# A change to a kernel

A Trainium2 kernel in raw Bass. Each change is traced through the code before it is run; then its result is given, and at the end why.

## The inputs

From the reference program:

~~~python
D_MODEL = 1024
BATCH = 1
SEQ = 512
DEPTH = 1
CHUNK = 64
EPS = 1e-6
A_HEADS = 8
A_HEAD_DIM = 64
A_WIDTH = A_HEADS * A_HEAD_DIM
A_LEFT_CHUNKS = 8
A_MAX_REL = 128
B_HEADS = 8
B_KEY_DIM = 64
B_VAL_DIM = 64
B_KWIDTH = B_HEADS * B_KEY_DIM
B_VWIDTH = B_HEADS * B_VAL_DIM
C_HEADS = 8
C_Q_RANK = 256
C_KV_RANK = 128
C_NOPE = 64
C_ROPE = 32
C_V = 64
C_WIDTH = C_HEADS * C_V
C_QBLOCK = 128
ROPE_BASE = 10000.0
N_BRANCH = 3
BRANCH_WIDTH = 512
D_FF = 4 * D_MODEL
IN_SPLIT_SIZES = (A_WIDTH, A_WIDTH, A_WIDTH,
                  B_KWIDTH, B_KWIDTH, B_VWIDTH, B_VWIDTH,
                  C_Q_RANK, C_KV_RANK, C_ROPE,
                  N_BRANCH * D_MODEL)
IN_COLS = sum(IN_SPLIT_SIZES)
DEPTH_2 = 2
Q_BLOCK = 128
N_MIXERS = 2
SB_HEADS = 16
SB_HEAD_DIM = D_MODEL // SB_HEADS
DIFF_HEADS = 8
DIFF_HEAD_DIM = D_MODEL // (2 * DIFF_HEADS)
DIFF_V_DIM = 2 * DIFF_HEAD_DIM
ROPE_THETA = 500000.0
ROT_DIM = DIFF_HEAD_DIM // 4
D_FF_2 = -(-8 * D_MODEL // (3 * 256)) * 256
def setup_inputs(seed=0):
    out = dict(first_inputs(seed))
    for name, value in second_inputs(seed + 1).items():
        if name != "x":
            out[name + "_2"] = value
    return out
def setup_inputs(seed=0):
    import zlib
    import numpy as np
    out = dict(_drawn_inputs(seed))
    spreads = {}
    factors = {'rel_bias': 3.809,
     'mla_q_norm_g': 8.0,
     'mla_kv_norm_g': 7.627,
     'attn_norm_2': 3.023,
     'q_norm_2': 8.0,
     'k_norm_2': 8.0,
     'lambda_q1_2': 4.648,
     'lambda_k1_2': 3.596,
     'lambda_q2_2': 3.644,
     'lambda_k2_2': 8.0,
     'sub_norm_2': 28.834,
     'ffn_norm_2': 3.21}
    for name, (base, spread) in spreads.items():
        noise = np.random.default_rng([zlib.crc32(name.encode()), seed]).standard_normal(out[name].shape)
        drawn = base * np.exp(spread * noise) if base else spread * noise
        out[name] = __import__('jax').numpy.asarray(drawn.astype(out[name].dtype))
    for name, factor in factors.items():
        out[name] = (out[name] * factor).astype(out[name].dtype)
    return out
~~~

## The kernel

This version passes the check below. Parts that the changes do not touch are left out, as marked.

~~~python
from contextlib import ExitStack
import numpy as np
import concourse.bass as bass
from concourse import mybir
ALU = mybir.AluOpType
ACT = mybir.ActivationFunctionType
F32 = mybir.dt.float32
F32R = mybir.dt.float32r
U32 = mybir.dt.uint32
I32 = mybir.dt.int32
AX = mybir.AxisListType.X
P = 128
# ... lines 13 to 28 left out
def const_array():
# ... lines 30 to 33 left out
    def put(n, v):
        c[:, CX[n]:CX[n] + v.shape[1]] = v
    put("ident", a == b)
    put("onesD", np.full((P, P), 1.0 / D))
    put("bd64", same / 64.0)
    put("ones128", np.full((P, P), 1.0 / 128))
    for lv in range(1, 7):
# ... lines 41 to 43 left out
        put(f"M{lv}", pairs.reshape(P, -1, 2, half)[:, :, 1, :].reshape(P, 32))
    put("M0", a % 64 == b[:, 0:64])
    put("AQ", -1.0 * (same & (a <= b)))
    put("AK", -1.0 * (same & (a > b)))
# ... lines 48 to 102 left out
                products, rest = t
                yield products, []
                if not ahead:
                    yield [], rest
                    rest = []
        owed += ratio
        while s and (owed >= 1 or not m):
            owed -= 1
            t = next(side, None)
            s = t is not None
            if s:
                yield t, rest
                rest = []
        yield [], rest
class Unit:
    def __init__(self, kind, w, k0, nk, c0, ncol, src, ev, **arg):
        self.kind, self.w, self.k0, self.nk, self.c0, self.ncol = kind, w, k0, nk, c0, ncol
        self.src, self.ev, self.arg = src, ev, arg
        self.n = ncol // P if kind == "rows" else 4
        self.chunks, self.banks = [], []
        self.done, self.act, self.dve, self.scaled = ([0] * self.n for _ in range(4))
        self.sig = self.tile = 0
    def keys(self):
        name, idx = self.w
        if self.kind == "rows":
            return [(name, idx, self.k0, self.nk, self.c0, self.ncol)]
        return [(name, idx, 2 * i, 2, self.c0, self.ncol) for i in range(4)]
    def end(self):
        return self.done[-1]
    def halved(self, j):
        return self.arg.get("halves") and j == self.n - 1
    def half_bank(self, j, half):
        return (self.banks[j], 4)[half]
def rows(w, k0, nk, c0, ncol, src, ev, **arg):
    return Unit("rows", w, k0, nk, c0, ncol, src, ev, **arg)
def cols(w, c0, ncol, src, ev, **arg):
    return Unit("cols", w, 0, 8, c0, ncol, src, ev, **arg)
PRODUCTS = (("A12", "B21"), ("A11", "B11"), ("A22", "T4"), ("S1", "T1"), ("S2", "T2"), ("S4", "B22"), ("S3", "T3"))
WEIGHT_PART = {n: i for i, n in enumerate(("A11", "A12", "A22", "A21", "S1", "S2", "S4", "S3"))}
TOKEN_SUMS = ("T1", "T2", "T3", "T4")
TOKEN_PARTS = {"B21": (4, 0), "B11": (0, 0), "B22": (4, 1)}
TOKEN_ORDER = ("B21", "B11", "B22")
class Seven:
    kind = "win"
    def __init__(self, w, c0, norm, stage, ev, **arg):
        self.w, self.c0, self.norm, self.stage, self.ev, self.arg = w, c0, norm, stage, ev, arg
        self.v = self.group = 0
# ... lines 150 to 155 stand in the diff
        i = (3 * self.group + role if self.ev != "relu2" else self.group) % 4
        return 2 * i, 2 * i + 1
class Attn:
    def __init__(self, name, heads, item0, X, TB, P1, PT):
        self.name, self.nt, self.item0 = name, 4 * heads, item0
        self.X, self.TB, self.P1, self.PT = X, TB, P1, PT
        self.e, self.w, self.t, self.o = 1, 2, 4, 5
    def i(self, i):
        return self.item0 + i + 1
    def pair(self, p):
        return self.item0 // 8 + p + 1
    def where(self, i):
        return i // 8, i % 8 // 2, i % 2
    def to(self, i):
        return self.PT[i // 8 % len(self.PT)][i % 2]
    def ends(self, n):
        return n // 8 if n % 8 == 7 and 0 <= n < self.nt else None
ATTN = {
    "A": Attn("A", 8, 0, (4, 5, 0, 1), (6,), (0, 1, 2, 3), (("F7", "F5"), ("F8", "F1"))),
    "C0": Attn("C0", 4, 32, (4, 5, 0), (6, 1), (4, 5, 6, 7), (("F7", "F2"),)),
    "C1": Attn("C1", 4, 48, (4, 5, 0), (6, 1), (4, 5, 6, 7), (("F7", "F2"),)),
}
class Diff:
    def __init__(self, g):
        self.g, self.P2, self.P1 = g, ((0, 1, 2), (0, 1, 2, 3))[g], ((3, 4), (4, 5))[g]
        self.PT = (("F8",) * 4, ("F8", "F0") * 2)[g]
    def X(self, i):
        return 0 if self.g and i and i % 2 == 0 else 4
    def late(self, i):
        return self.g == 0 or i == 1
    def ms(self, h):
        return 5 if self.g == 0 and h == 3 else 6
    def i(self, i):
        return 16 * self.g + i + 1
    def h(self, h):
        return 4 * self.g + h + 1
    def since(self, n, k):
        for h in range(4):
            if n == 4 * h + 7 + k + (h < 3):
                return h
DIFF = (Diff(0), Diff(1))
C_BANKS = (5, 0, 4)
C_HEADS = (("F1", "F3"), ("F4", "F0"))
SB_X, SB_T, SB_O = (4, 6), (6, 4), (0, 1)
GAIN_OF = ("mix", "ffn", "both", "ffn0", "attn1", "ffn1")
H_OF_NORM = (0, 2, 3, 4, 5, 6)
NORM_OF_H = {e: v for v, e in enumerate(H_OF_NORM)}
# ... lines 203 to 206 left out
class Plan:
# ... lines 208 to 226 left out
    def low(self):
# ... lines 228 to 239 left out
    def place(self, u):
        while len(u.banks) < u.n:
            u.banks.append(self.banks[self.turn % len(self.banks)])
            self.turn += 1
    def lead(self, units, a, b):
        for u in units:
            self.place(u)
            for j in range(u.n):
                rest = self.due()
                if b == u.nk:
                    first = self.split(units[0].chunks[0] + 2)
                    rest = first + self.ready(u, j) + (self.low() if j else []) + rest
                else:
                    rest = self.low() + rest
# ... lines 254 to 279 left out
    def dense(self, units, more=None, crossed=False, hold=0):
# ... lines 281 to 294 left out
        for u, piece in order:
            tick, extra = self.low() + self.due(), (more or {}).get(n, [])
# ... lines 297 to 300 left out
            self.place(u)
# ... lines 302 to 316 left out
            if u.kind == "cols" and piece[2] == 8:
                if piece[0] == 3:
                    tick.append(("ev", u))
                    if u.ev == "dq":
                        self.heads(u)
                tick += self.split(u.chunks[piece[0]] + 2)
            yield [("mm", u, *piece)], tick
        rest = self.due(True)
        if rest:
            yield [], rest
    def seven(self, u, k):
        first, i = [], u.product(k)
        if k in (2, 5):
            first.append(("wc", u, {2: 1, 5: 2}[k]))
        if k == 5:
            self.defer(1, "wc", u, 3)
        if k in (1, 4):
            first.append(("wcp", u, {1: 1, 4: 2}[k]))
        if i + 3 < 7 * (u.last + 1):
            first.append(("wo_hi", i + 3))
        if i + 2 < 7 * (u.last + 1):
            first.append(("wo_lo", i + 2))
        if k == 6 and u.v + 2 <= u.last:
            first += [("wq", self.wins[u.v + 2]), ("ws", self.wins[u.v + 2])]
        if k == 6:
            self.defer(1, "wc", u, 4)
            if u.ev == "gate":
                self.defer(1, "wsig", u, 0)
                self.defer(2, "wsig", u, 1)
                self.defer(3, "wf", u, 0)
                self.defer(4, "wf", u, 1)
            else:
                for t in range(2):
                    self.defer(1 + t, "wf", u, t)
                    self.defer(1 + t, "wf_hi", u, t)
                    self.defer(2 + t, "wf_lo", u, t)
        return first
    def preparation(self, v, stage, wins, tick):
        more, w = {}, wins[0].v
        last_up = self.last_up[stage]
        def put(n, *step):
            more.setdefault(n, []).append(step)
        put(tick + 3, "wq", wins[0])
        for m in range(8):
            put((13, 14, 15, 17, 18, 19, 21, 22)[m], "hn", v, stage, m)
        put(14, "ws", wins[0])
# ... lines 363 to 378 stand in the diff
        return more
    def run(self, ticks):
        for t in ticks:
            for part in t:
                self.steps.extend(part)
    def attn(self, a):
        for n in range(a.nt + a.o + 2):
            yield [("at", a, n)]
    def diff(self, d):
        for n in range(23):
            yield ([("df_soft", d, n - 1)] if d.g and 1 <= n < 17 else []) + [("df", d, n)]
            h = d.since(n, 1)
            if h is not None:
                yield [("df_norm", d, h)]
            if d.g == 0 and n < 16:
                yield [("df_soft", d, n)]
    def sb(self, g):
        for s in range(15):
            yield [("sb", g, s)]
    def hgrn(self):
        for _ in range(2):
            yield []
        for p in range(4):
            yield [("h_turn", p)]
        for tt in range(4):
            yield [("h_decay", tt)] + {2: [("h_sum", 0)], 3: [("h_part", 0, 1)]}.get(tt, [])
        exps = [(p, lv) for p in range(4) for lv in (1, 2, 3, 7, 4, 5, 6)]
        ends = []
        yield [("h_zero",), ("h_part", 0, 2), ("h_exp", *exps.pop(0))]
        yield [("h_weigh", 0, 1), ("h_part", 0, 3), ("h_exp", *exps.pop(0))]
        weigh = [(0, 2)]
        for p in range(4):
            for lv in range(8):
                tick = [("h_weigh", *w) for w in weigh]
                weigh = []
                part = {1: (p, 4), 2: (p, 5), 3: (p, 6), 4: (p + 1, 1), 5: (p + 1, 2), 7: (p + 1, 3)}.get(lv)
                if part is not None and part[0] < 4:
                    tick.append(("h_part", *part))
                if lv == 3 and p < 3:
                    tick.append(("h_sum", p + 1))
                if ends:
                    tick.append(ends.pop(0))
                if lv < 7:
                    tick.append(("h_score", p, lv))
                    if lv == 2:
                        tick.append(("h_state", p))
# ... lines 425 to 450 left out
        yield [("c_rope",)]
        yield from steps(0)
        second, a = steps(1), ATTN["C0"]
        for i, tick in enumerate(self.attn(a)):
            yield tick + (second.pop(0) if i >= a.nt else [])
        yield from second
        yield from self.attn(ATTN["C1"])
    @property
    def gates(self):
        return [u for u in self.wins if u.ev == "gate"]
    def gate_up(self, n, y):
        out = []
        for m in range(0, 8, 2):
            gates = [rows(("w_in", 0), 0, 8, 4000 + n * 1024 + (m + j) * P, P, ("h", 0), "gate", at=n * 8 + m + j)
                     for j in range(2)]
            up = rows(("w_branch", n), 0, 4, m * P, 256, (y, 0), "up", n=n, m=m, gates=gates)
            self.ups += [(up, 0), (up, 1)]
            out += gates + [up]
        return out
    def out(self, w, k0, nk, src, norm=None, **arg):
        ncol = 1024 // nk
        return [rows(w, k0, nk, c0, ncol, src, "out", m=c0 // P, norm=norm, **arg) for c0 in range(0, D, ncol)]
    def make(self):
        win, win2a, win2b = ("w_in", 0), ("w_in_2", 0), ("w_in_2", 1)
        h0, h1 = ("h", 0), ("merged", 1)
        uA = [rows(win, 0, 8, j * P, P, h0, "qcopy", to="F0", j=j) for j in range(4)]
        uA += [rows(win, 0, 8, 512 + j * P, P, h0, "kcopy", to="F2", j=j) for j in range(4)]
        uA += [cols(win, 1024, 512, h0, "vcopy", to="F3")]
        uB = [rows(win, 0, 8, 1536 + j * P, P, h0, "bq", j=j, wk=4 + j) for j in range(4)]
        uB += [rows(win, 0, 8, 3072 + j * P, P, h0, "bg", j=j, wk=4 + j) for j in range(4)]
        uF = [cols(win, 2048, 512, h0, "bf"), cols(win, 2560, 512, h0, "vcopy", to="F0")]
        uGA = self.gate_up(0, "yA")
        uC = [cols(win, 3584, 416, h0, "c")]
        uGB = self.gate_up(1, "yB")
        uGC = self.gate_up(2, "yC")
        uO = self.out(("w_out", 0), 0, 8, h1, norm=1, add=True)
        ff1, ff2a, ff2b = [], [], []
        tile, self.f_tile = 0, []
        self.wins, self.last_up, self.sequence = [], [], []
        for c in range(8):
            self.f_tile.append(tile)
            up = [rows(("w_ff1", 0), 0, 8, c * 512 + j * P, P, ("h", 2), "relu2", f=c, j=j, tile=tile + j) for j in range(4)]
            if c > 1:
                up = [Seven(("w_ff1", 0), c * 512 + j * P, 1, 0, "relu2", f=c, j=j, tile=tile + j) for j in (0, 2)]
            ff1.append((up, self.out(("w_ff2", 0), 4 * c, 4, ("f", c), norm=2 if c == 7 else None)))
            tile += 4
        for idx, ff, e, norm in ((0, ff2a, 4, 4), (1, ff2b, 6, None)):
# ... lines 498 to 509 stand in the diff
                ff.append((up, self.out(("w_down_2", idx), k0, nj, ("f", f), norm=norm if c == 5 else None,
                                        ship=idx == 1 and c == 5)))
                tile += nj
        ff2b[5][1][-1].arg["halves"] = True
        uq, uk, uv, ud = [], [], [], []
        for g in range(2):
            f = ("F0", "F2", "F3") if g == 0 else ("F4", "F6", "F8")
            uq.append([rows(win2a, 0, 8, g * 512 + j * P, P, ("h", 3), "qcopy", to=f[0], j=j) for j in range(4)])
            uk.append([rows(win2a, 0, 8, 1024 + g * 512 + j * P, P, ("h", 3), "kcopy", to=f[1], j=j) for j in range(4)])
            uv.append([cols(win2a, 2048 + g * 512, 512, ("h", 3), "vcopy", to=f[2])])
            q, k, v = ("F1", "F3", "F4") if g == 0 else ("F6", "F2", "F7")
            ud.append([cols(win2b, g * 512, 512, ("h", 5), "dq", raw="F0", to=q, at=2 * g),
                       cols(win2b, 1024 + g * 512, 512, ("h", 5), "dq", raw="F5", to=k, at=2 * g + 1),
                       cols(win2b, 2048 + g * 512, 512, ("h", 5), "vcopy", to=v)])
        uoS = [self.out(("w_out_2", 0), 4 * g, 4, (f"yS{g}", 0), norm=3 if g else None) for g in range(2)]
        uoD = [self.out(("w_out_2", 1), 4 * g, 4, (f"yD{g}", 0), norm=5 if g else None) for g in range(2)]
        self.uA, self.uB, self.uF, self.uGA, self.uC, self.uGB, self.uGC, self.uO = uA, uB, uF, uGA, uC, uGB, uGC, uO
        self.ff1, self.ff2a, self.ff2b, self.uq, self.uk, self.uv, self.ud = ff1, ff2a, ff2b, uq, uk, uv, ud
        self.uoS, self.uoD = uoS, uoD
        def chain(ff):
            out = list(ff[0][0])
            out += [u for u in ff[1][0] if u.kind == "rows"] + ff[0][1] + [u for u in ff[1][0] if u.kind == "win"]
            for c in range(2, len(ff)):
                n = len(ff[c][0]) // 2
                out += ff[c][0][:n] + ff[c - 1][1][:2] + ff[c][0][n:] + ff[c - 1][1][2:]
            return out + ff[-1][1]
        for stage, ff in enumerate((ff1, ff2a, ff2b)):
            own = [u for u in chain(ff) if u.kind == "win"]
            for n, u in enumerate(own):
                u.v, u.group = len(self.wins), n if stage == 0 else n // 2
                self.wins.append(u)
            for u in own:
                u.last, u.others = own[-1].v, own
            for u, after in zip(chain(ff), chain(ff)[1:]):
                if u.kind == "win":
                    self.sequence += [(u, k) for k in range(7) if k not in u.at]
                    for n, (x, k) in enumerate(self.sequence):
                        x.at[k] = n
                    if after.kind == "win":
                        self.sequence[-1:] = [(after, 0), (u, 6)]
                        after.at[0], u.at[6] = len(self.sequence) - 2, len(self.sequence) - 1
            self.last_up.append([u for up, _ in ff for u in up if u.kind == "rows"][-1])
            turn = 0
            for _, outs in ff:
                for u in outs:
                    while len(u.banks) < u.n:
# ... lines 556 to 604 left out
        def gated(v, stage, tick=7):
            more = roots(v, tick=tick)
            for n, steps in self.preparation(v, stage, [u for u in self.wins if u.stage == stage], tick).items():
# ... lines 608 to 713 left out
SEMS = """pos gain con con2 x0 x1 x2 x3 bias xr0 xr1 xr2 xr3 cw out raw0 raw1
# ... lines 715 to 725 left out
    hn t_s t_hi t_lo b_hi b_lo wq0 wq1 w_s wo_hi wo_lo w_mm w_cp w_c w_sig w_f""".split()
class Once:
    def __init__(self, e, S):
        self.e, self.S, self.seen = e, S, {}
# ... lines 730 to 733 left out
class Memory:
    def __init__(self, nc, ctx):
# ... lines 736 to 738 left out
        self.hh, self.hl = sb("hh", 8 * T, F32R), sb("hl", 8 * T, F32R)
# ... lines 740 to 758 left out
        self.ps = ctx.enter_context(nc.psum_tensor("ps", [P, 8 * T], F32))
# ... lines 760 to 817 left out
    def operand(self, i):
        s = i % 4
        if s < 2:
            return [self.wx[:, 1024 * n + 512 * s:1024 * n + 512 * s + 512].rearrange("p (k c) -> p k c", k=4) for n in range(2)]
        cs = slice(256 + 128 * (s - 2), 384 + 128 * (s - 2))
        return [b[:].rearrange("p (k t) -> p k t", k=8)[:, 0:4, cs] for b in (self.hh, self.hl)]
    def weight_part(self, v, name):
        n = WEIGHT_PART[name]
        return self.Q[v % 2][:, 512 * n:512 * n + 512]
# ... lines 827 to 833 left out
    def tokens(self, name):
        if name in TOKEN_PARTS:
            return [self.token_part(b[:], name) for b in (self.hh, self.hl)]
        return [self.token_sum(b, TOKEN_SUMS.index(name)) for b in (self.sums_high, self.sums_low)]
# ... lines 838 to 933 left out
def tensor_program(pe, S, B, plan):
# ... lines 935 to 950 left out
    def mm_rows(u, a, b):
        j, hi, lo = a // u.nk, *B.chunk(u, 0)
# ... lines 953 to 959 left out
        for k in ks:
            at.wait_ge(*src_ready(plan, u.src, k)[0])
            pe.matmul(out, hi[:, k, cs], B.tile(u.src, k)[0], start=k == 0, stop=False)
        at.wait_ge(*(("w_open_lo", u.chunks[0] + 1) if opened else ("w_lo", u.chunks[0] + 1)))
        for k in ks:
            pe.matmul(out, lo[:, k, cs], B.tile(u.src, k)[0], start=False, stop=False)
        for k in ks:
            at.wait_ge(*src_ready(plan, u.src, k)[1])
            last = pe.matmul(out, hi[:, k, cs], B.tile(u.src, k)[1], start=False, stop=k == u.nk - 1)
# ... lines 969 to 971 left out
    def mm_cols(u, i, a, b):
        hi, lo = B.chunk(u, i)
        at.wait_ge("w_hi", u.chunks[i] + 1)
        at.wait_ge("w_lo", u.chunks[i] + 1)
        for n in range(a, b):
            kk, tt = n // 4, n % 4
            k = 2 * i + kk
            if k == 0:
                empty(u.banks[tt])
            out = B.bank[u.banks[tt]][:, 0:u.ncol]
            high, low = src_ready(plan, u.src, k)
            ts = slice(k * T + tt * P, k * T + tt * P + P)
            at.wait_ge(*high)
            pe.matmul(out, B.hh[:, ts], hi[:, kk, :], start=k == 0, stop=False)
            pe.matmul(out, B.hh[:, ts], lo[:, kk, :], start=False, stop=False)
            at.wait_ge(*low)
            last = pe.matmul(out, B.hl[:, ts], hi[:, kk, :], start=False, stop=k == 7)
            if k == 7:
                last.then_inc(S["mm"], 1)
                emptied[u.banks[tt]] = plan.freed(u, tt)
        if b == 8 and i < 3:
            last.then_inc(S["mm"], 1)
    def mm_half(u, a, b):
        j, half, hi, lo = a // u.nk, a % u.nk // 2, *B.chunk(u, 0)
        at.wait_ge("w_hi", u.chunks[0] + 1)
        at.wait_ge("w_lo", u.chunks[0] + 1)
        cs, ts = slice(j * P, (j + 1) * P), slice(256 * half, 256 * half + 256)
        empty(u.half_bank(j, half))
        out = B.bank[u.half_bank(j, half)][:, ts]
        for k in range(u.nk):
            high, low = src_ready(plan, u.src, k)
            at.wait_ge(*high)
            at.wait_ge(*low)
            pe.matmul(out, hi[:, k, cs], B.tile(u.src, k)[0][:, ts], start=k == 0, stop=False)
            pe.matmul(out, lo[:, k, cs], B.tile(u.src, k)[0][:, ts], start=False, stop=False)
            last = pe.matmul(out, hi[:, k, cs], B.tile(u.src, k)[1][:, ts], start=False, stop=k == u.nk - 1)
        last.then_inc(S["mm"], 1)
    def seven(u, k):
        i, (p, q), half = u.product(k), u.banks(), u.v % 2
        if k == 0:
            empty(q)
        elif k == 1:
            empty(p)
        elif k == 2:
            at.wait_ge("w_cp", 2 * u.v + 1)
        elif k == 4:
            at.wait_ge("w_c", 4 * u.v + 1)
        elif k == 5:
            empty(3)
        elif k == 6:
            at.wait_ge("w_c", 4 * u.v + 2)
# ... lines 1023 to 1029 stand in the diff
        for n in range(4):
            pe.matmul(out, hi[:, n, :], high[:, n, :], start=n == 0 and k not in (4, 6), stop=False, skip_group_check=True)
        at.wait_ge("b_lo" if name in TOKEN_ORDER else "t_lo", ready)
        for n in range(4):
            pe.matmul(out, hi[:, n, :], low[:, n, :], start=False, stop=False, skip_group_check=True)
        at.wait_ge("wo_lo", i + 1)
        for n in range(4):
            last = pe.matmul(out, lo[:, n, :], high[:, n, :], start=False, stop=n == 3, skip_group_check=True)
        last.then_inc(S["w_mm"], 1)
        if k == 5:
            emptied[3] = (("w_c", 4 * u.v + 3),)
        elif k == 6:
            emptied[p], emptied[q] = (("w_c", 4 * u.v + 4),), (("w_cp", 2 * u.v + 2),)
    def mm(u, i, a, b):
        if u.kind == "rows" and u.halved(a // u.nk):
            mm_half(u, a, b)
        elif u.kind == "rows":
            mm_rows(u, a, b)
        else:
            mm_cols(u, i, a, b)
    def stat(v):
        bank, ones = empty(7), B.const("onesD")
        at.wait_ge("con", 16)
        at.wait_ge("n_add", 7 * v + 7)
        pe.matmul(bank[:], ones, B.W[0][:], start=True, stop=True).then_inc(S["n_st"], 1)
        emptied[7] = (("n_r", 2 * v + 1),)
        if v == 2:
            bank = empty(6)
            at.wait_ge("fin_add", 7)
            pe.matmul(bank[:], ones, B.fin(0), start=True, stop=True).then_inc(S["fin_st"], 1)
            emptied[6] = (("fin_t", 1),)
    def column(v):
        bank = empty(6)
        at.wait_ge(*root_ready(H_OF_NORM[v]))
        for tt in range(4):
            last = pe.matmul(bank[:, tt:tt + 1], B.W[8][:, tt * P:(tt + 1) * P], ident[:, 0:1], start=True, stop=True)
        last.then_inc(S["n_ct"], 1)
        emptied[6] = (("n_c", COLUMN_OF[v] + 1),)
    def attn_scores(a, i):
        p, qt, hf = a.where(i)
        nk, qs = (qt + 1) * P, slice(qt * P, (qt + 1) * P)
        b = a.X[i % len(a.X)]
        bank = empty(b)
        if a.name == "A":
            for name, n in plan.freed(plan.uA[p], 0) + plan.freed(plan.uA[4 + p], 0):
                at.wait_ge(name, n)
            rr = slice(64 * hf, 64 * hf + 64)
# ... lines 1077 to 1350 left out
def scalar_program(act, S, B, plan, load_table, gains):
# ... lines 1352 to 1365 left out
    def split(n):
# ... lines 1367 to 1370 left out
        act.copy(B.wh[s][:, 0:nk * ncol], B.raw[s][:, 0:nk * ncol]).then_inc(S["w_hi"], 1)
    def open_part(n, i):
        cs = open_columns(i)
        at.wait_ge(f"raw{n}", 16)
        act.copy(B.wh[n][:, cs], B.raw[n][:, cs]).then_inc(S["w_hi" if i else "w_open"], 1)
# ... lines 1376 to 1402 left out
    def merge(m):
        if m >= 4:
            at.wait_ge("mm", plan.uGC[-1].end())
        at.wait_ge("x_add", 8 + m + 1)
        act.copy(B.tile(("merged", 1), m)[0], B.xt(m)).then_inc(S["h_hi"], 1)
    def ev(u, *js):
        if u.ev in ("bq", "bg", "gate", "fgate"):
            return sigmoid(u)
        for j in js or range(u.n):
# ... lines 1412 to 1421 left out
            elif u.ev == "relu2":
                n = u.arg["tile"]
                at.wait_ge("ev_d", u.dve[j])
                if n >= 4:
                    at.wait_ge("f_hi", n - 3)
                    at.wait_ge("f_lo", n - 3)
                act.activation(B.W[4 + n % 4][:], B.W[n % 4][:], ACT.Square).then_inc(S["ev_a"], 1)
                at.wait_ge("ev_a", u.act[j])
                high(u, 4 + n % 4)
            elif u.ev == "fup":
                at.wait_ge("ev_d", u.dve[0])
                high(u, u.arg["wk"])
            elif u.ev == "out" and u.arg["norm"] is not None:
                at.wait_ge("ev_d", u.dve[j])
                normed_high(u.arg["norm"], u.arg["m"] + j)
    def ev_low(u, j):
        squares(u.arg["norm"], u.arg["m"] + j)
    def high(u, w):
        js = slice(u.arg["j"] * T, (u.arg["j"] + 1) * T)
        act.copy(B.pair(("f", u.arg["f"]))[0][:, js], B.W[w][:]).then_inc(S["f_hi"], 1)
    def sigmoid(u):
        bank = B.bank[u.banks[0]]
        if u.ev == "gate":
            w = B.W[u.arg["at"] % 4]
            bank = w
        else:
            w = B.W[u.arg["wk"]]
            if "before" in u.arg:
                at.wait_ge("ev_d", u.arg["before"].dve[0])
                if u.ev == "fgate":
                    at.wait_ge("f_lo", u.arg["before"].arg["tile"] + 1)
        at.wait_ge("ev_s", u.scaled[0])
        act.activation(w[:], bank[:], ACT.Exp, scale=-1.0).then_inc(S["ev_a"], 1)
        if u.ev == "fgate":
            sig2(u)
            sig3(u)
    def sig_tile(u):
        return B.W[u.arg["at"] % 4 if u.ev == "gate" else u.arg["wk"]]
    def sig2(u):
        at.wait_ge("ev_a", u.act[0])
        act.activation(sig_tile(u)[:], sig_tile(u)[:], ACT.Ln, bias=one).then_inc(S["sig"], 1)
    def sig3(u):
        at.wait_ge("sig", u.sig - 1)
        act.activation(sig_tile(u)[:], sig_tile(u)[:], ACT.Exp, scale=-1.0).then_inc(S["sig"], 1)
    def weight_high(i):
        u, k = plan.sequence[i]
        name = PRODUCTS[k][0]
        if i >= 4:
            at.wait_ge("w_mm", i - 3)
        if name[0] == "A":
# ... lines 1472 to 1480 stand in the diff
    def part_high(stage, i, last_up):
        at.wait_ge("hn", 8 * stage + 8)
        at.wait_ge("mm", last_up.end())
        act.copy(B.token_part(B.hh[:], TOKEN_ORDER[i]), B.token_part(B.Q[1][:], TOKEN_ORDER[i])).then_inc(S["b_hi"], 1)
    def seven_sigmoid(u, t):
        to, n = B.W[u.tiles(1)[t]], 3 * (2 * plan.gates.index(u) + t)
        if u.group:
            at.wait_ge("w_f", 2 * (u.v - 2) + 2)
        else:
            at.wait_ge("f_hi", u.others[1].arg["tile"])
            at.wait_ge("f_lo", u.others[1].arg["tile"])
        at.wait_ge("w_c", 4 * u.v + 3 + t)
        act.activation(to[:], B.W[u.tiles()[t]][:], ACT.Exp, scale=-1.0).then_inc(S["w_sig"], 1)
        at.wait_ge("w_sig", n + 1)
        act.activation(to[:], to[:], ACT.Ln, bias=one).then_inc(S["w_sig"], 1)
        at.wait_ge("w_sig", n + 2)
        act.activation(to[:], to[:], ACT.Exp, scale=-1.0).then_inc(S["w_sig"], 1)
    def seven_copy(u, n):
        q = B.bank[u.banks()[1]]
        a, b = (B.W[i] for i in u.tiles(2 if u.ev == "up" else 0))
        if n == 1:
            if u.ev == "up" and u.group:
                at.wait_ge("w_f", 2 * (u.v - 2) + 2)
            else:
                tiles, back = [x.arg["tile"] for x in u.others if "tile" in x.arg], u.group - (4 if u.ev == "relu2" else 2)
                free = tiles[back] + 2 if back >= 0 else tiles[0]
                at.wait_ge("f_hi", free)
                at.wait_ge("f_lo", free)
            at.wait_ge("w_mm", u.product(0) + 1)
            act.copy(a[:, 0:256], q[:, 0:256]).then_inc(S["w_cp"], 1)
        else:
            at.wait_ge("w_mm", u.product(3) + 1)
            act.copy(b[:], q).then_inc(S["w_cp"], 1)
    def seven_high(u, t):
        j = u.arg["j"] + t
        at.wait_ge("w_f", 2 * u.v + t + 1)
        act.copy(B.pair(("f", u.arg["f"]))[0][:, j * T:(j + 1) * T],
                 B.W[u.tiles(2 if u.ev == "up" else 0)[t]][:]).then_inc(S["f_hi"], 1)
    def bf(u, i):
        k = B.f4("F1")
        if i < 2:
            for n in (2 * i, 2 * i + 1):
                at.wait_ge("bf_m", n + 1)
                act.activation(B.W[4 + n][:], B.W[4 + n][:], ACT.Exp, scale=-1.0).then_inc(S["bf_e"], 1)
                at.wait_ge("bf_e", 2 * n + 1)
                act.activation(B.W[4 + n][:], B.W[4 + n][:], ACT.Ln, bias=one).then_inc(S["bf_e"], 1)
        else:
# ... lines 1528 to 1530 left out
    def attn(a, n):
# ... lines 1532 to 1545 left out
        if p is not None:
# ... lines 1547 to 1549 left out
            act.copy(B.R[0][:, ys], B.bank[7][:]).then_inc(S["at_yh"], 1)
    def turned(a, i):
# ... lines 1552 to 1556 left out
        act.copy(dst, src).then_inc(S["at_p"], 1)
    def diff(d, n):
        h = d.since(n, 3)
        if h is not None:
            at.wait_ge("df_y", d.h(h))
            act.copy(B.R[2 * d.g][:, h * T:(h + 1) * T], B.W[7 + h % 2][:]).then_inc(S["df_yh"], 1)
# ... lines 1563 to 1577 left out
    def diff_copy(d, i):
# ... lines 1579 to 1586 left out
        act.copy(B.f4(d.PT[h])[:, 0:qt + 1, qt * P:(qt + 1) * P], src).then_inc(S["df_p"], 1)
# ... lines 1588 to 1596 left out
    def h_sum(p):
# ... lines 1598 to 1603 left out
        act.copy(B.h_sums(p), B.bank[6][:]).then_inc(S["hg_cp"], 1)
# ... lines 1605 to 1622 left out
        act.activation(B.h_parts(), B.h_squares(), ACT.Ln, bias=eps, scale=1.0).then_inc(S["hg_r"], 1)
        at.wait_ge("hg_r", 2 * p + 1)
        act.activation(w, w, ACT.Exp, scale=-0.5).then_inc(S["hg_r"], 1)
    def h_low(p):
        at.wait_ge("hg_d", 2 * p + 2)
        to = B.R[2][:, p * T:(p + 1) * T].rearrange("p (t c j) -> p t c j", c=2, j=64)
        act.copy(to, B.h_tokens()).then_inc(S["yb_h"], 1)
# ... lines 1630 to 1648 left out
    def c_heads(g, h, n, name):
        if h % 2:
# ... lines 1651 to 1654 left out
            act.copy(B.F[name][0:96, h * T:(h + 1) * T], B.bank[(6, 1)[h % 2]][0:96, :]).then_inc(S["c_kta"], 1)
    def c_qt(g, h):
        c_heads(g, h, 0, C_HEADS[g][0])
    def c_kv(g, tt):
# ... lines 1659 to 1663 left out
        act.copy(B.c_heads("F2", tt)[:, :, 0:64], src[:, :, 0:64]).then_inc(S["c_ka"], 1)
    def c_kt(g, h):
        c_heads(g, h, 1, C_HEADS[g][1])
    def sb(g, s):
        if g == 0 and s == 0:
            load_table(SIGMOID)
        if 2 <= s < 14:
# ... lines 1671 to 1674 left out
            act.copy(B.sb_turned(v)[:, :, 0:n], B.two_banks(SB_T[g])[:, :, 0:n]).then_inc(S["sb_p"], 1)
        if 3 <= s and s % 3 == 2:
            v, p, _ = sb_item(g, s - 3)
            at.wait_ge("sb_o", v + 1)
            act.copy(B.R[2 * g][:, p * T:(p + 1) * T], B.bank[SB_O[p % 2]][:]).then_inc(S["sb_yh"], 1)
# ... lines 1680 to 1708 left out
    todo = {"begin": begin, "late": late, "split": split, "open": open_part, "first": first, "sq": sq, "root": root, "root2": root2, "merge": merge, "at": attn, "df": diff, "df_soft": diff_soft, "df_norm": diff_norm,
# ... lines 1710 to 1712 left out
            "wo_hi": weight_high, "t_hi": token_high, "b_hi": part_high, "wsig": seven_sigmoid, "wcp": seven_copy, "wf_hi": seven_high}
# ... lines 1714 to 1716 left out
def vector_program(dve, S, B, plan):
    at = Once(dve, S)
    x_done = {}
    def low(lo, src, hi, name):
        dve.tensor_tensor(lo, src, hi.bitcast(F32), ALU.subtract).then_inc(S[name], 1)
# ... lines 1722 to 1775 left out
    def split_low(n):
# ... lines 1777 to 1780 left out
        low(B.wl[s][:, 0:nk * ncol], B.raw[s][:, 0:nk * ncol], B.wh[s][:, 0:nk * ncol], "w_lo")
# ... lines 1782 to 1785 left out
    def open_part(n, i):
        cs = open_columns(i)
        at.wait_ge(*(("w_hi", n + 1) if i else ("w_open", n + 1)))
        low(B.wl[n][:, cs], B.raw[n][:, cs], B.wh[n][:, cs], "w_lo" if i else "w_open_lo")
# ... lines 1790 to 1817 left out
    def merge(m):
        hi, lo = B.tile(("merged", 1), m)
        at.wait_ge("h_hi", 8 + m + 1)
        low(lo, B.xt(m), hi, "h_lo")
# ... lines 1822 to 1851 left out
            elif u.ev == "c" and j % 2 == 0:
                at.wait_ge("n_c", 1)
                at.wait_ge("mm", u.done[j])
                dve.tensor_scalar(B.F["F4"][:, j * 416:(j + 1) * 416], bank[:, 0:416], B.column(0)[:, j:j + 1], None,
                                  ALU.mult).then_inc(S["ev_d"], 1)
            elif u.ev == "gate":
                n = u.arg["at"]
                if n >= 4:
                    before, i = plan.ups[n - 4]
                    at.wait_ge("ev_d", before.dve[i])
                    if before.arg["n"]:
                        at.wait_ge("x_add", plan.x_added[before.arg["n"], before.arg["m"] + i])
                scale(u, j, B.W[n % 4])
            elif u.ev == "relu2":
                n = u.arg["tile"]
                if n >= 4:
                    at.wait_ge("ev_a", plan.tile_unit[n - 4].act[0])
                at.wait_ge(*root_ready(u.src[1]))
                at.wait_ge("mm", u.done[j])
                dve.scalar_tensor_tensor(out=B.W[n % 4][:], in0=bank[:], scalar=0.0, in1=B.W[8][:], op0=ALU.max,
                                         op1=ALU.mult).then_inc(S["ev_d"], 1)
                tile_low(u, B.W[4 + n % 4])
            elif u.ev == "fgate":
                scale(u, j, bank)
            elif u.ev == "fup":
                w = B.W[u.arg["wk"]]
                scale(u, j, bank)
                at.wait_ge("ev_d", u.arg["gate"].dve[0])
                at.wait_ge("ev_s", u.scaled[j])
                dve.tensor_tensor(w[:], bank[:], w[:], ALU.mult).then_inc(S["ev_d"], 1)
                tile_low(u, w)
            elif u.ev == "up":
                ev_up(u, j, bank)
            elif u.ev == "out":
                ev_out(u, j, bank)
    def ev3(u):
        bank, w = B.bank[u.banks[0]], B.W[u.arg["wk"]]
        at.wait_ge("ev_s", u.scaled[0])
        at.wait_ge("sig", u.sig)
        dve.tensor_tensor(w[:], bank[:], w[:], ALU.mult).then_inc(S["ev_d"], 1)
    def ev_low(u, j):
        normed_low(u.arg["norm"], u.arg["m"] + j)
    def tile_low(u, w):
        hi, lo = B.pair(("f", u.arg["f"]))
        js = slice(u.arg["j"] * T, (u.arg["j"] + 1) * T)
        at.wait_ge("f_hi", u.arg["tile"] + 1)
        low(lo[:, js], w[:], hi[:, js], "f_lo")
# ... lines 1899 to 1905 stand in the diff
        at.wait_ge("n_r", 2 * v + 2)
        at.wait_ge("h_hi", 8 * H_OF_NORM[v] + m + 1)
        dve.scalar_tensor_tensor(out=B.normed()[:, m, :], in0=B.xt(m), scalar=B.gain_of(v, m), in1=B.W[8][:],
                                 op0=ALU.mult, op1=ALU.mult).then_inc(S["hn"], 1)
    def token_sums(stage, k):
        hn, out = B.normed(), B.token_sum(B.sums, k)
        first, second = slice(0, 256), slice(256, 512)
        at.wait_ge("hn", 8 * stage + (8 if k else 4))
        a, b = {0: (hn[:, 0:4, second], hn[:, 0:4, first]), 1: (hn[:, 4:8, second], B.token_sum(B.sums, 0)),
                2: (hn[:, 4:8, second], hn[:, 0:4, second]), 3: (hn[:, 4:8, first], B.token_sum(B.sums, 1))}[k]
        if k % 2:
            at.wait_ge("t_s", 4 * stage + k)
        dve.tensor_tensor(out, a, b, ALU.subtract).then_inc(S["t_s"], 1)
    def token_low(stage, k):
        at.wait_ge("t_s", 4 * stage + 4)
        at.wait_ge("t_hi", 4 * stage + k + 1)
        low(B.token_sum(B.sums_low, k), B.token_sum(B.sums, k), B.token_sum(B.sums_high, k), "t_lo")
    def part_low(stage, i):
        at.wait_ge("b_hi", 3 * stage + i + 1)
        hi, lo = B.tokens(TOKEN_ORDER[i])
        low(lo, B.token_part(B.Q[1][:], TOKEN_ORDER[i]), hi, "b_lo")
    def combine(u, n):
        p = B.bank[u.banks()[0]]
        r, v = B.bank[3][:, 256:512] if u.v % 2 else B.bank[3][:, 0:256], u.v
        a, b = (B.W[i] for i in u.tiles(2 if u.ev == "up" else 0))
        if n == 1:
            at.wait_ge("w_cp", 2 * v + 1)
            at.wait_ge("w_mm", u.product(1) + 1)
            dve.tensor_tensor(a[:, 0:256], p[:, 0:256], a[:, 0:256], ALU.add).then_inc(S["w_c"], 1)
        elif n == 2:
            at.wait_ge("w_cp", 2 * v + 2)
            at.wait_ge("w_mm", u.product(4) + 1)
            dve.tensor_tensor(a[:, 256:512], p[:, 0:256], b[:, 256:512], ALU.add).then_inc(S["w_c"], 1)
        elif n == 3:
            at.wait_ge("w_mm", u.product(5) + 1)
            at.wait_ge("w_c", 4 * v + 2)
            dve.tensor_tensor(a[:, 256:512], r, a[:, 256:512], ALU.add).then_inc(S["w_c"], 1)
        else:
            at.wait_ge("w_mm", u.product(6) + 1)
            halves = b[:].rearrange("p (h t) -> p h t", h=2)
            dve.tensor_tensor(halves, p[:, 0:256].unsqueeze(1).to_broadcast([P, 2, 256]), halves, ALU.add).then_inc(S["w_c"], 1)
    def seven_value(u, t):
        at.wait_ge("w_c", 4 * u.v + 3 + t)
        if u.ev == "relu2":
            w = B.W[u.tiles()[t]]
            dve.scalar_tensor_tensor(out=w[:], in0=w[:], scalar=0.0, in1=w[:], op0=ALU.max, op1=ALU.mult).then_inc(S["w_f"], 1)
        elif u.ev == "gate":
# ... lines 1953 to 1959 left out
    def seven_low(u, t):
        (hi, lo), j = B.pair(("f", u.arg["f"])), u.arg["j"] + t
        js = slice(j * T, (j + 1) * T)
        at.wait_ge("f_hi", u.arg["tile"] + t + 1)
        low(lo[:, js], B.W[u.tiles(2 if u.ev == "up" else 0)[t]][:], hi[:, js], "f_lo")
# ... lines 1965 to 2020 left out
    def attn(a, n):
# ... lines 2022 to 2028 left out
        if p is not None:
# ... lines 2030 to 2032 left out
            low(B.R[1][:, ys], B.bank[7][:], B.R[0][:, ys], "at_yl")
# ... lines 2034 to 2058 left out
    def diff(d, n):
# ... lines 2060 to 2068 left out
        if h is not None:
            hs = slice(h * T, (h + 1) * T)
            at.wait_ge("df_yh", d.h(h))
            low(B.R[2 * d.g + 1][:, hs], B.W[7 + h % 2][:], B.R[2 * d.g][:, hs], "df_yl")
# ... lines 2073 to 2155 left out
    def h_low(p):
        ps = slice(p * T, (p + 1) * T)
        at.wait_ge("yb_h", p + 1)
        to, high = (B.R[i][:, ps].rearrange("p (t c j) -> p t c j", c=2, j=64) for i in (3, 2))
        low(to, B.h_tokens(), high, "yb_l")
# ... lines 2161 to 2184 left out
    def sb(g, s):
# ... lines 2186 to 2197 left out
        if 3 <= s and s % 3 == 2:
# ... lines 2199 to 2201 left out
            low(B.R[2 * g + 1][:, ys], B.bank[SB_O[p % 2]][:], B.R[2 * g][:, ys], "sb_yl")
# ... lines 2203 to 2214 left out
    todo = {"late": late, "late2": late2, "split_low": split_low, "open": open_part, "first": first, "add": add, "root": root, "root2": root2, "xfin": xfin, "column": column,
            "merge": merge, "ev": ev, "ev_low": ev_low, "ev_half": ev_half, "ev2": ev2, "ev3": ev3, "bf": bf, "at": attn, "df": diff, "df_soft": diff_soft, "h_turn": h_turn, "h_decay": h_decay, "h_part": h_part, "h_weigh": h_weigh, "h_state": h_state, "h_query": h_query,
            "h_score": h_score, "h_fin": h_fin, "h_low": h_low, "c_norm": c_norm, "c_turn": c_turn, "c_qt": c_qt, "c_kv": c_kv,
            "c_kt": c_kt, "sb": sb, "dn_sum": dn_sum, "dn_mul": dn_mul, "wo_lo": weight_low, "hn": normed, "t_sum": token_sums, "t_lo": token_low,
            "b_lo": part_low, "wc": combine, "wf": seven_value, "wf_lo": seven_low}
# ... lines 2220 to 2222 left out
def gpsimd_program(pool, S, B, plan):
# ... lines 2224 to 2255 left out
    def weight_sums(u):
        at.wait_ge(f"wq{u.v % 2}", 16 * (u.v // 2 + 1))
        for out, a, b, op in (("S1", "A21", "A22", ALU.add), ("S2", "S1", "A11", ALU.subtract),
                              ("S4", "A12", "S2", ALU.subtract), ("S3", "A11", "A21", ALU.subtract)):
            alone()
            pool.tensor_tensor(B.weight_part(u.v, out), B.weight_part(u.v, a), B.weight_part(u.v, b), op).then_inc(S["w_s"], 1)
# ... lines 2262 to 2388 left out
def sync_program(sp, S, B, plan, dram):
# ... lines 2390 to 2442 left out
    def seven(u):
        if u.v - u.others[0].v >= 2:
            at.wait_ge("wo_lo", plan.wins[u.v - 2].product(6) + 1)
        elif u.v % 2:
            at.wait_ge("t_s", 4 * u.stage + 4)
            at.wait_ge("b_lo", 3 * u.stage + 3)
# ... lines 2449 to 2459 left out
    S = {n: ctx.enter_context(nc.semaphore(n)) for n in SEMS}
    B = Memory(nc, ctx)
# ... lines 2462 to 2521 left out
~~~

## The check

Each version is built for the chip and then run in the instruction-level simulator with its race detector on. The run must end, and the outputs must be finite and agree with the reference within bounds. A version can fail by a data race, a semaphore race, a deadlock, NaN or inf, wrong values, a read of memory that it has not written, or a refusal by the build. The simulator fills memory that was never written with NaN and refuses most reads of bytes that still belong to an earlier tile.

## Change 1, to the kernel above

~~~diff
--- before.py
+++ after.py
@@ -150,6 +150,8 @@
         self.at = {}
     def product(self, k):
         return self.at[k]
+    def place(self, i):
+        return i - 7 * self.others[0].v
     def banks(self):
         return ((4, 5), (6, 7))[self.v % 2]
     def tiles(self, role=0):
@@ -363,16 +365,16 @@
         for k in range(4):
             put((21, 24, 26, 28)[k], "t_sum", stage, k)
             put((25, 26, 28, 30)[k], "t_hi", stage, k)
-        end = 32 if stage == 0 else 48
+        end = 32
         for k in range(4):
-            put((29, 33, 34, 35)[k] if stage == 0 else (30, 33, 37, 41)[k], "t_lo", stage, k)
+            put((29, 31, 36, 38)[k], "t_lo", stage, k)
         put(29, "wo_hi", 7 * w)
         put(31, "wo_lo", 7 * w)
         put(30, "wo_hi", 7 * w + 1)
         put(end - 1, "wo_lo", 7 * w + 1)
         for i in range(3):
             put(end + i, "b_hi", stage, i, last_up)
-            put(end + 1 + i + (3 if stage == 0 else 0), "b_lo", stage, i)
+            put(end + 1 + i, "b_lo", stage, i)
         put(end + 4, "wq", wins[1])
         put(end + 4, "ws", wins[1])
         put(end + 3, "wo_hi", 7 * w + 2)
@@ -498,12 +500,12 @@
             for c in range(6):
                 up, k0, nj, f = [], max(4 * c - 2, 0), 4 if c else 2, 8 + 6 * idx + c
                 self.f_tile.append(tile)
-                for j in range(nj if c < 2 else 0):
+                for j in range(2 if c == 1 else nj if c == 0 else 0):
                     c0, wk = (k0 + j) * P, (k0 + j) % 8
                     gate = rows(("w_gate_2", idx), 0, 8, c0, P, ("h", e), "fgate", wk=wk)
                     up += [gate, rows(("w_up_2", idx), 0, 8, c0, P, ("h", e), "fup", gate=gate, wk=wk, f=f, j=j,
                                       tile=tile + j)]
-                for j in ((), (), (0, 2))[min(c, 2)]:
+                for j in ((), (2,), (0, 2))[min(c, 2)]:
                     c0 = (k0 + j) * P
                     gate = Seven(("w_gate_2", idx), c0, e - 1, 1 + idx, "gate")
                     up += [gate, Seven(("w_up_2", idx), c0, e - 1, 1 + idx, "up", gate=gate, f=f, j=j, tile=tile + j)]
@@ -1023,7 +1025,7 @@
         first, second = slice(0, 256), slice(256, 512)
         out = {0: B.bank[q][:, first], 2: B.bank[q][:, first], 3: B.bank[q][:, second],
                5: B.bank[3][:, second if half else first]}.get(k, B.bank[p][:, first])
-        (hi, lo), (high, low), name = B.operand(i), B.tokens(PRODUCTS[k][1]), PRODUCTS[k][1]
+        (hi, lo), (high, low), name = B.operand(u.place(i)), B.tokens(PRODUCTS[k][1]), PRODUCTS[k][1]
         ready = TOKEN_ORDER.index(name) + 1 + 3 * u.stage if name in TOKEN_ORDER else TOKEN_SUMS.index(name) + 1 + 4 * u.stage
         at.wait_ge("wo_hi", i + 1)
         at.wait_ge("b_hi" if name in TOKEN_ORDER else "t_hi", ready)
@@ -1472,9 +1474,9 @@
             at.wait_ge(f"wq{u.v % 2}", 16 * (u.v // 2 + 1))
         else:
             at.wait_ge("w_s", 4 * u.v + WEIGHT_PART[name] - 3)
-        if i == 7 * u.others[0].v + 2:
+        if u.place(i) == 2:
             at.wait_ge("mm", plan.last_up[u.stage].end())
-        act.copy(B.operand(i)[0], B.weight_part(u.v, name).rearrange("p (k c) -> p k c", k=4)).then_inc(S["wo_hi"], 1)
+        act.copy(B.operand(u.place(i))[0], B.weight_part(u.v, name).rearrange("p (k c) -> p k c", k=4)).then_inc(S["wo_hi"], 1)
     def token_high(stage, k):
         at.wait_ge("t_s", 4 * stage + k + 1)
         act.copy(B.token_sum(B.sums_high, k), B.token_sum(B.sums, k)).then_inc(S["t_hi"], 1)
@@ -1899,7 +1901,7 @@
     def weight_low(i):
         u, k = plan.sequence[i]
         name = PRODUCTS[k][0]
-        hi, lo = B.operand(i)
+        hi, lo = B.operand(u.place(i))
         at.wait_ge("wo_hi", i + 1)
         low(lo, B.weight_part(u.v, name).rearrange("p (k c) -> p k c", k=4), hi, "wo_lo")
     def normed(v, stage, m):
~~~

### Trace

1. Hunks in order.
- `Seven.place(i)` is added: the product index relative to the stage's first window.
- `preparation`: `end` is 32 for all stages. `t_lo` moves to ticks 29, 31, 36, 38. `b_lo` moves to `end+1+i`. The `b_hi`, `wo_lo`, `wo_hi`, `wq` and `ws` steps follow `end`. Touched: `sums_low`, `hh`/`hl`, `Q[1]`, `wx`.
- `make`: in ff2a and ff2b, chunk c=1 keeps two row pairs and gains one gate/up `Seven` pair at j=2.
- PE `seven`, `weight_high` and `weight_low` index `B.operand` by `u.place(i)`. The wait on `last_up` uses `place(i) == 2`.

2. Window counts. Stage 0 has chunks 2..7 with two windows each, so 12 (v 0..11). Stages 1 and 2 had 4 chunks x 4 = 16 and now have 18. The stages start at v = 12 and v = 30, both even, so `Q[v % 2]` parity holds and the `elif u.v % 2` branch in `sync_program.seven` still selects the second window. The last window is 47, odd as 43 was, so bank 4's parity for the `halved` unit is unchanged.

3. Operand slots. Stage 2 starts at product 7*30 = 210, and 210 % 4 = 2. With the old index the first two operands would land in `hh`/`hl` columns 256..511 of k 0..3 before the `last_up` wait. With `place`, products 210, 211, 212, 213 take slots 0, 1, 2, 3. Slots 2 and 3 are in `hh`, and the wait on `last_up[...]end()` falls at place 2, the first `hh` slot. All three users changed alike, so reader and writers agree.

4. Does slot reuse inside a stage still have its wait? `at.wait_ge("w_mm", i - 3)` means products up to i-4 are complete, and i-4 shares place % 4 with i. `weight_low` waits `wo_hi >= i+1`, behind that same wait.

5. Slot reuse across the boundary is less direct. Stage 1 covers 84..209. Place 124 (product 208) is slot 0 and place 125 (209) is slot 1. Product 210 writes slot 0 but waits only `w_mm >= 207`, and 211 only `>= 208`. Can ScalarE get there while 208 is being read? The final out units of ff2a, the differential branch and 8 row units of stage 2 lie between. ScalarE evacuations before tick 29 of the gated part wait on `mm` counts from much later matmuls, and the Trainium skill's TensorE page states that matmuls start and complete in program order. The missing direct count is covered by those `mm` waits.

6. Preparation ticks. Stage 0 has 4+4 row units before its windows and used `end` = 32; stages 1 and 2 had 4+8 and used 48, so a unit takes 4 ticks. They now have 4+4, giving 32. The c=0 outs have 2 units of nk=2, n=4: 16 k-steps. At the same 2 k-steps per tick that is 8 ticks, so the first product is near tick 40. The last preparation steps are `t_lo` 3 at tick 38 and `wq`/`ws` of `wins[1]` at 36. `wo_hi` 7w, 7w+1, 7w+2 come at 29, 30, 35. `wo_lo` 7w and 7w+1 come at 31 both. `wo_lo` 7w+2 and `wo_hi` 7w+3 come with product k=0. No operand is missing.

7. Deadlock through `b_hi`? At tick 32 ScalarE waits `last_up.end()`, and `last_up` is the c=1, j=1 up row unit, the last rows unit in `chain`, in ticks 28..31. Its split and bank evacuations belong to earlier ticks. VectorE's `b_lo` at 33, 34, 35 each follow their `b_hi` at 32, 33, 34. No cycle shows in printed lines; the body of `dense` is partly left out.

8. `t_lo` against its producers: `t_sum` at 21, 24, 26, 28; `t_hi` at 25, 26, 28, 30; `t_lo` at 29, 31, 36, 38. Each has its `t_s` and `t_hi` counts first. PE waits `t_lo` by value. T4 is needed first at k=2, around tick 42.

9. Did moving `t_lo` behind `b_lo` drop an implied order? Before, `b_lo` 3 followed all `t_lo` on VectorE, so the DMA into `Q[1]`, which waits `t_s` and `b_lo`, also followed them. Now `t_lo` 2 and 3 may run beside that DMA. `t_lo` touches `sums`, `sums_high` and `sums_low`, not the normed data. The explicit list `t_s`, `b_lo` covers the readers of the normed data in `Q[1]` seen in print (`token_sums`, `part_high`, `part_low`). The allocation of the sums is left out, so an alias cannot be proven either way; the parts of `Q[1]` are full (8 x 512 columns) with normed data still unread when `sums` is written, which speaks against one there.

10. Layout of `sequence`. `chain` puts c=1 rows, c=0 outs, then c=1 windows, then `ff[2][0][:2]`. Four windows now run back to back (12, 13, 14, 15 in stage 1). The swap places (14,0) before (13,6). Bank q of v=14 is (4,5)[1] = 5, last used by v=12; `emptied` was set at v=12's k=6 to `w_cp >= 26`. Bank p=4 waits `w_c >= 52`, and that `wc` is deferred one tick after v=12's k=6. Bank 3 carries `w_c >= 4v+3` from the previous window. All are issued before they are needed.

11. Semaphore order at the new adjacency. v=13 has `wc` 4 at its k=6 plus one tick, while v=14's `wc` 1 comes at its k=2, two ticks after. `w_cp` of v=14 starts at its k=1, after v=13's k=4. Values 4v+n and 2v+n keep their order.

12. W tiles. Group 0 uses pairs 0, 1, 2; group 1 uses 3, 0, 1. Gate of group 1 (pair 3) waits `f_hi`/`f_lo >= tiles[0]`, which is base+4: two c=0 tiles and two c=1 row tiles, all row uses done. Its sigmoid (pair 0) waits `w_f` of gate 0. Up of group 1 (pair 1) waits `w_f >= 2*(v-2)+2`, the up of group 0. Group 2's gate (pair 2) waits `tiles[0] + 2`, the highs and lows of group 0's up. The `seven_value` gate lines are left out.

13. Values and f buffers. For c=1, k0=2 and j=2, c0 = 512 and tiles base+4, base+5 follow rows base+2, base+3, so the `f_hi` order stays. `seven_high` writes columns j*T for j=2, 3. c=2's first writes follow the c=0 outs through `w_mm`, since PE issued those outs before c=1's windows.

14. Weighing. Slot misalignment was the obvious hazard of 18 windows and `place` closes it at all three users. The riskiest new access is product 210's write to slot 0 with a count short by two, closed by later `mm` waits. Next is `t_lo` after `b_lo`, where placement is unseen. No fault follows from printed lines; the forecast is a pass.

Verdict before the run: it passes the check (chance of passing: 80 in 100).

### Result

The version passed the check. It also gave the right result on a Trainium2 chip.

## Why change 1 passed

A near version failed with a data race:

~~~text
RaceCondition: Single-core race (core 0)
WRITE(hh) without proper synchronization with prior op READ(hh) which is PE instruction #9443, but this WRITE is only synchronized with PE instructions through #9440.
Prior Instruction I-11623 :  PE Matmult wait:S[w_lo]>=218 out=[dt.float32@ps_set+512:[[4096, 128], [1, 512]]] in=[dt.float32r@hh_set:[[4096, 128], [1, 512]], dt.float32r@wl1_set:[[1024, 128], [1, 128]]] start_tensor_calc=False stop_tensor_calc=False tile_size=(128, 128) tile_position=(0, 0) 
Current Instruction I-22277 : ACT TensorCopy wait:S[wq0]>=256 out=[dt.float32r@hh_set+256:[[4096, 128], [512, 4], [1, 128]]] in=[dt.float32@Q0_set+512:[[4096, 128], [1, 512]]]  update:S[wo_hi]++1
~~~

From that version to this one:

~~~diff
--- before.py
+++ after.py
@@ -151,4 +151,6 @@
     def product(self, k):
         return self.at[k]
+    def place(self, i):
+        return i - 7 * self.others[0].v
     def banks(self):
         return ((4, 5), (6, 7))[self.v % 2]
@@ -1024,5 +1026,5 @@
         out = {0: B.bank[q][:, first], 2: B.bank[q][:, first], 3: B.bank[q][:, second],
                5: B.bank[3][:, second if half else first]}.get(k, B.bank[p][:, first])
-        (hi, lo), (high, low), name = B.operand(i), B.tokens(PRODUCTS[k][1]), PRODUCTS[k][1]
+        (hi, lo), (high, low), name = B.operand(u.place(i)), B.tokens(PRODUCTS[k][1]), PRODUCTS[k][1]
         ready = TOKEN_ORDER.index(name) + 1 + 3 * u.stage if name in TOKEN_ORDER else TOKEN_SUMS.index(name) + 1 + 4 * u.stage
         at.wait_ge("wo_hi", i + 1)
@@ -1473,7 +1475,7 @@
         else:
             at.wait_ge("w_s", 4 * u.v + WEIGHT_PART[name] - 3)
-        if i == 7 * u.others[0].v + 2:
+        if u.place(i) == 2:
             at.wait_ge("mm", plan.last_up[u.stage].end())
-        act.copy(B.operand(i)[0], B.weight_part(u.v, name).rearrange("p (k c) -> p k c", k=4)).then_inc(S["wo_hi"], 1)
+        act.copy(B.operand(u.place(i))[0], B.weight_part(u.v, name).rearrange("p (k c) -> p k c", k=4)).then_inc(S["wo_hi"], 1)
     def token_high(stage, k):
         at.wait_ge("t_s", 4 * stage + k + 1)
@@ -1900,5 +1902,5 @@
         u, k = plan.sequence[i]
         name = PRODUCTS[k][0]
-        hi, lo = B.operand(i)
+        hi, lo = B.operand(u.place(i))
         at.wait_ge("wo_hi", i + 1)
         low(lo, B.weight_part(u.v, name).rearrange("p (k c) -> p k c", k=4), hi, "wo_lo")
~~~

The easiest place to break was the operand slot. Stages 1 and 2 now have 18 windows each, so stage 2 starts at window 30, product 210, and 210 % 4 = 2. In `operand`, slots 2 and 3 lie in `hh` and `hl`, columns 256 to 511 of k 0 to 3, while the stage's row units still read all of `hh`.

The near version indexed `B.operand(i)` and, in `weight_high`, waited for `last_up` only at product 212. Its message fits product 210: `wait:S[wq0]>=256` gives window 30, `Q0_set+512` is A12, and the output `hh_set+256` is slot 2. The pending reader is a PE matmul over 512 columns of `hh_set` with `wl1_set`, instruction #9443, while ScalarE was synchronized only through #9440.

`return i - 7 * self.others[0].v` makes product 210 place 0, in `wx`. Place 2 is then the first `hh` operand, where `if u.place(i) == 2:` puts the wait on `plan.last_up[u.stage].end()`. PE, `weight_high` and `weight_low` all use the same place. Before the change stage 2 began at product 196, and 196 % 4 = 0, which protected the plain index. Inside a stage, `w_mm >= i - 3` still frees the slot. The deciding rule comes from the code, and the message confirms it. The simulator pass and the chip result are reported separately.

The trace in hindsight. The forecast was right. Step 3 decided it: 210 % 4 = 2, the unguarded `hh` write under the old index, and `place` at all three users. Step 7 is false where it calls `last_up` "the last rows unit in `chain`": `out` units are rows too and `chain` ends with them; it is the last rows unit of the `up` lists. The boundary argument in step 5 (product 210 waits for 207 where 209 would free slot 0) leaned on evacuation code partly left out. Steps 7, 9 and 12 also met left-out lines: the body of `dense`, the allocation of the sums, and the gate branch of `seven_value`. The pass reports no race or deadlock there, for this schedule in the simulator.

To carry over. When a change alters how many items an earlier stage contributes, recompute each later stage's starting index modulo the ring size, and check that a guard tied to one position still precedes the first write into memory shared with other readers.
